# A change to a kernel

A Trainium2 kernel in Tile. Each change is traced through the code before it is run; then its result is given, and at the end why.

## The inputs

From the reference program:

~~~python
D_MODEL = 1024
BATCH = 1
SEQ = 1024
DEPTH = 2
DEC_BATCH = 8
DEC_SEQ = 16
PAST_LEN = 128
CHUNK = 64
EPS = 1e-6
Q_BLOCK = 128
MLA_HEADS = 6
MLA_Q_RANK = 256
MLA_KV_RANK = 128
MLA_NOPE = 64
MLA_ROPE = 32
MLA_V = 64
ROPE_BASE = 10000.0
GLA_HEADS = 4
GLA_DK = 64
GLA_DV = 64
GLA_GATE_RANK = 16
GLA_GATE_NORM = 16.0
CA_HEADS = 6
CA_DIM = 64
CA_BAND = 8
REL_CLIP = 128
D_FF = 4 * D_MODEL
MLA_W = MLA_HEADS * MLA_V
GLA_W = GLA_HEADS * GLA_DV
CA_W = CA_HEADS * CA_DIM
IN_SPLITS = (MLA_Q_RANK, MLA_KV_RANK, MLA_ROPE,
             GLA_HEADS * GLA_DK, GLA_HEADS * GLA_DK, GLA_W, GLA_GATE_RANK, GLA_W,
             CA_W, CA_W, CA_W)
D_IN = sum(IN_SPLITS)
kernel_name = "hybrid_streaming_mla_gla_chunkband_step"
f32 = jnp.float32
_first_inputs = setup_inputs
_narrow_inputs = setup_inputs
~~~

The reference program's inputs, by name, type and shape:

~~~text
x_prompt: float32 [1, 1024, 1024]
x_sample: float32 [8, 16, 1024]
cache_mla_ckv: float32 [2, 8, 128, 128]
cache_mla_krope: float32 [2, 8, 128, 32]
state_gla: float32 [2, 8, 4, 64, 64]
cache_ca_k: float32 [2, 8, 128, 6, 64]
cache_ca_v: float32 [2, 8, 128, 6, 64]
norm1: float32 [2, 1024]
w_in: float32 [2, 1024, 2608]
mla_q_norm: float32 [2, 256]
mla_w_qup: float32 [2, 256, 576]
mla_kv_norm: float32 [2, 128]
mla_w_kvup: float32 [2, 128, 768]
gla_w_gate2: float32 [2, 16, 256]
gla_gate_bias: float32 [2, 256]
gla_out_norm: float32 [2, 256]
ca_rel_bias: float32 [2, 257, 6]
w_out: float32 [2, 1024, 1024]
norm2: float32 [2, 1024]
w_up: float32 [2, 1024, 4096]
w_down: float32 [2, 4096, 1024]
final_norm: float32 [1024]
~~~

## The kernel

This version passes the check below. Parts that the changes do not touch are left out, as marked.

~~~python
from contextlib import ExitStack
import numpy as np
import concourse.bass as bass
import concourse.tile as tile
from concourse import mybir
from concourse.masks import make_identity
F32 = mybir.dt.float32
F32R = mybir.dt.float32r
U32 = mybir.dt.uint32
AF = mybir.ActivationFunctionType
ALU = mybir.AluOpType
AX = mybir.AxisListType
P = 128
DEPTH = 2
NP_ = 1024
NS = 128
NT = NP_ + NS
G = 384
NG = NT // G
KD = 8
EPS = 1e-6
NEG = -1.0e30
N_STREAM = 8
LEVELS = (32, 16, 8, 4, 2, 1)
MLA_SCALE2 = 96.0
SM_N1, SM_N2, SM_QN, SM_KVN, SM_GN, SM_GB = 0, 8, 16, 18, 19, 21
SM_W = 23
C_QL, C_CKV, C_MIX, C_GQ, C_GK, C_GO, C_CQ, C_CK, C_CV, C_GV = 0, 2, 3, 4, 6, 8, 10, 13, 16, 19
N_CH = 21
def body(ctx, tc, t):
    nc = tc.nc
    cpool = ctx.enter_context(tc.tile_pool(name="const", bufs=1))
    hpool = ctx.enter_context(tc.tile_pool(name="h", bufs=48))
    ppool = ctx.enter_context(tc.tile_pool(name="piece", bufs=8))
    wpool = ctx.enter_context(tc.tile_pool(name="wts", bufs=3))
    small = ctx.enter_context(tc.tile_pool(name="small", bufs=4))
    V, S, T, GP = nc.vector, nc.scalar, nc.tensor, nc.gpsimd
    uid = [0]
    NOSYNC = mybir.DependencyInfo(mybir.DependencyClass.NoSync, mybir.DependencyReason.SCHED_ONLY)
    def nm(s):
        uid[0] += 1
        return f"{s}_{uid[0]}"
    def mm(*a, **k):
        i = T.matmul(*a, **k).ins
        if infill[0]:
            while len(fq) > thr[0]:
                fq.pop(0)
            if len(fq) >= thr[0]:
                tc.add_manual_dep(i, fq.pop(0), NOSYNC, reason="order")
            fq.append(i.name)
    infill, fq = [False], []
    SQ_POOL = ((5, 7), (2, 5, 7))
    thr = [20]
    TH = (20, 16, 20, 16)
    def tr(out, in_, idn):
        T.transpose(out, in_, idn)
    def load(dst, src):
        nc.sync.dma_start(dst, src)
    def store(dst, src):
        nc.sync.dma_start(dst, src)
    def open_pool(stack, s):
        return stack.enter_context(tc.tile_pool(name=nm(s), bufs=1, reuse_waits="tile"))
    def hpc(s, dt=F32R):
        return hpool.tile([P, G], dt, tag="h", name=nm(s))
    def hset(s):
        return [(hpc(s + "H"), hpc(s + "L")) for _ in range(NG)]
    def piece(s, shape=None, dt=F32):
        return ppool.tile(list(shape) if shape else [P, G], dt, tag="p", name=nm(s))
    pstack = ExitStack()
    pcur = {}
    def banks(**bufs):
        pstack.close()
        pcur.clear()
        pcur.update(pool=pstack.enter_context(tc.tile_pool(name=nm("psum"), bufs=1, space=bass.MemoryType.PSUM,
                                                           reuse_waits="tile")), **bufs)
    def bank(tag, s):
        return pcur["pool"].tile([P, 512], F32, tag=tag, name=nm(s), bufs=pcur[tag])
    banks(d=6, nm=2)
    def sm(s, w=1, bufs=12):
        return small.tile([P, w], F32, tag=f"sm{w}", name=nm(s), bufs=bufs)
    S.preload_act_table_set("natural_log_exp_and_others")
    ident = cpool.tile([P, P], F32, name="ident")
    make_identity(nc, ident)
    onec = cpool.tile([P, 1], F32, name="onec")
    V.memset(onec, 1.0)
    hsel = cpool.tile([P, 2], F32, name="hsel")
# ... lines 87 to 89 left out
    rope = cpool.tile([P, NT], F32, name="rope")
    lmask = cpool.tile([P, 6, 64], F32, name="lmask")
    smask = cpool.tile([P, N_STREAM], F32, name="smask")
    fnorm = cpool.tile([P, KD], F32, name="fnorm")
    rm = cpool.tile([P, G + P], F32, name="rm")
# ... lines 95 to 97 left out
    cqbd = cpool.tile([P, N_STREAM, 32], F32, name="cqbd")
    GP.memset(cqbd.rearrange("p s k -> p (s k)"), 0.0)
    def sub_l(eng, lo, src, h):
        eng.tensor_tensor(lo, src, h.bitcast(F32), ALU.subtract)
    wextra, wturn = [None], [0]
    def wsplit(src, shape, name, eng=None):
        raw = wpool.tile([P] + shape, F32, tag="wr", name=nm(name + "r"), bufs=2)
        nc.sync.dma_start(raw, src)
        wturn[0] += 1
        pool, n = (wextra[0], 1) if wextra[0] is not None and wturn[0] % 3 == 0 else (wpool, 2)
        h = pool.tile([P] + shape, F32R, tag="wh", name=nm(name + "h"), bufs=n)
        lo = pool.tile([P] + shape, F32R, tag="wl", name=nm(name + "l"), bufs=n)
        S.activation(h, raw, AF.Copy)
        sub_l(eng or V, lo, raw, h)
        return h, lo
    def copy(o, i, scale=1.0):
        S.activation(o, i, AF.Copy, scale=scale)
    def gsl(g):
        return slice(g * G, (g + 1) * G)
    def inv_rms(srcs, width, scale=1.0, heads=1, pool=SQ_POOL):
        pt = bank("nm" if "nm" in pcur else "tp", "ms")
        accs = {}
        for i, c in enumerate(srcs):
            q = ppool.tile([P, G], F32, tag="q", name=nm("sq"), bufs=4)
# ... lines 122 to 150 left out
    def norm_group(xs, gains, hs, g, pool=SQ_POOL):
        r = inv_rms([x[:, gsl(g)] for x in xs], 1024.0, pool=pool)
        for c in range(KD):
            hs[c].append((hpc("hH"), hpc("hL")))
            f = piece("hf")
            V.scalar_tensor_tensor(f, xs[c][:, gsl(g)], gains[:, c:c + 1], r, ALU.mult, ALU.mult)
            copy(hs[c][g][0], f)
            sub_l(V if c % 2 else GP, hs[c][g][1], f, hs[c][g][0])
    def new_h():
        return [[] for _ in range(KD)]
    def dense3():
        return [bank("d", "z")[:, :G] for _ in range(3)]
    def mm_step(outs, w, r, first, last_):
        for i, (wi, ri) in enumerate(((0, 0), (0, 1), (1, 0))):
            for g, o in outs:
                mm(o, w[wi], r[g][ri], start=first and i == 0, stop=last_ and i == 2)
    STEP = 3 * 3 * 163
    xstack = ExitStack()
    xpool = open_pool(xstack, "x")
    xs = [xpool.tile([P, NT], F32, name=nm("x")) for _ in range(KD)]
    smls = [cpool.tile([P, SM_W], F32, name=f"smalls{l}") for l in range(DEPTH)]
    first = (C_CQ, C_CK, C_CV)
    def load_first(l, i):
        return wsplit(t["w_in"][l, first[i]], [KD, P], f"win{first[i]}", GP if i == l == 0 else V)
    wxstack = ExitStack()
    wextra[0] = open_pool(wxstack, "wx")
    ws = []
    for g in range(NG):
        for c in range(KD):
            load(xs[c][:, gsl(g)], t["x"][:, c, gsl(g)])
        if g == 0:
            load(smls[0], t["smalls"][0])
# ... lines 183 to 190 left out
    for l in range(DEPTH):
        sml = smls[l]
        gate2 = rope[32:48, l * 256:(l + 1) * 256]
        nc.sync.dma_start(gate2, t["gate2"][l])
        zs, osd = t["zs"][l], t["os"][l]
        xsrc = t["x"] if l == 0 else t["xspill"]
        emitted = set()
        def z_evac(ci, g, o):
            gs = gsl(g)
            z = piece("z")
            if ci == C_MIX:
                tm = piece("ropet")
                copy(z[0:64], o[0:64])
                V.tensor_tensor(z[64:96], o[96:128], rope[96:128, gs], ALU.mult)
                V.tensor_tensor(tm[64:96], o[64:96], rope[64:96, gs], ALU.mult)
                V.tensor_tensor(z[64:96], z[64:96], tm[64:96], ALU.add)
                store(t["o_kr"][l, :, gs], z[64:96])
                store(zs[ci, 0:96, gs], z[0:96])
                return
            copy(z, o, 0.125 if C_GQ <= ci < C_GK or C_CQ <= ci < C_CK else 1.0)
            if ci == C_CKV:
                r = inv_rms([z], 128.0)
                V.scalar_tensor_tensor(z, z, sml[:, SM_KVN:SM_KVN + 1], r, ALU.mult, ALU.mult)
                store(t["o_ckv"][l, :, gs], z)
                return
            if ci in (C_QL, C_QL + 1):
                qlat.append(z)
                if ci == C_QL:
                    return
                r = inv_rms(qlat, 256.0, MLA_SCALE2)
                for c in range(2):
                    V.scalar_tensor_tensor(qlat[c], qlat[c], sml[:, SM_QN + c:SM_QN + c + 1], r, ALU.mult, ALU.mult)
                    h, lo = hpc("qlH"), hpc("qlL")
                    copy(h, qlat[c])
                    sub_l(V if c else GP, lo, qlat[c], h)
                    qls[c].append((h, lo))
                qlat.clear()
                return
            store(zs[ci, :, gs], z)
            lo = max(gs.start, 512)
            if lo < gs.stop:
                if C_CK <= ci < C_CV:
                    store(t["o_ck"][l, ci - C_CK, :, lo - 512:gs.stop - 512], z[:, lo - gs.start:])
                if C_CV <= ci < C_GV:
                    store(t["o_cv"][l, ci - C_CV, :, lo - 512:gs.stop - 512], z[:, lo - gs.start:])
        def behind_norm(ws, put):
            for g in range(NG):
                for i, w in enumerate(ws):
                    o = bank("d", "z")[:, :G]
                    for k in range(KD):
                        mm_step([(g, o)], (w[0][:, k, :], w[1][:, k, :]), hs[k], k == 0, k == KD - 1)
                    put(i, g, o)
        qlat, qls = [], ([], [])
        order = (C_CQ + 1, C_CK + 1, C_CV + 1, C_CQ + 2, C_CK + 2, C_CV + 2, C_MIX, C_GQ, C_GK, C_GV, C_GO,
                 C_GQ + 1, C_GK + 1, C_GV + 1, C_GO + 1, C_CKV)
        def dense(o, w, r, n):
            for k in range(n):
                mm_step([(0, o)], (w[0][:, k, :], w[1][:, k, :]), [r(k)], k == 0, k == n - 1)
        weng = [GP]
        def in_filler():
            for ci in order:
                w = wsplit(t["w_in"][l, ci], [KD, P], f"win{ci}", weng[0])
                for g in range(NG):
                    o = bank("d", "z")[:, :G]
                    dense(o, w, lambda k: hs[k][g], KD)
                    z_evac(ci, g, o)
                    if g == NG - 1:
                        emitted.add(ci)
                    yield KD * STEP / 3
            ws = [wsplit(t["w_in"][l, C_QL + c], [KD, P], "winq", weng[0]) for c in range(2)]
            for g in range(NG):
                for c in range(2):
# ... lines 263 to 265 left out
                    yield KD * STEP / 3
                if g == 1 and 0 in done:
                    os1[0] = load_o(KOUT, 0)
            emitted.update((C_QL, C_QL + 1))
        hs = new_h()
        for g in range(NG):
            with tc.high_priority(offset=100):
                norm_group(xs, sml[:, SM_N1:SM_N1 + 8], hs, g, ((), ()) if l == g == 0 else SQ_POOL)
        if l > 0:
            for c in range(KD):
# ... lines 276 to 280 left out
        def first_put(i, g, o):
            z_evac(first[i], g, o)
# ... lines 283 to 288 left out
        def ensure(*cis):
            while any(c not in emitted for c in cis):
                next(filler[0])
        def drive(primary, pc, fc):
            pd = fd = 0.0
            while True:
                if filler[0] is not None and fd / fc < pd / pc:
                    try:
                        infill[0] = True
                        c = next(filler[0])
                        infill[0] = False
                        if c is not None:
                            fd += c
                            continue
                    except StopIteration:
                        infill[0] = False
                        filler[0] = None
                try:
# ... lines 307 to 310 left out
        def drain():
            if filler[0] is not None:
                for _ in filler[0]:
                    pass
            filler[0] = None
        def merge(*gens):
            gens = list(gens)
            while gens:
                for x in list(gens):
                    try:
                        yield next(x)
                    except StopIteration:
                        gens.remove(x)
        def attention(unit_iter, ap, wmax, ny, lag):
            state = {}
            def s_step(u, a):
                W = u.nk(a) * P
                halves = [(0, W)] if W <= 512 else [(0, W // 2), (W // 2, W)]
                sc = [bank("s", "s") for _ in halves]
                u.scores(a, sc, halves, W)
                u.mask(a, sc, W)
                n = len(halves)
                ng, ss = sm("ng", n), sm("ss", n)
                for x, (lo, hi) in enumerate(halves):
                    V.tensor_reduce(ng[:, x:x + 1], sc[x][:, :hi - lo], AX.X, ALU.max, negate=True)
                if n > 1:
                    V.tensor_tensor(ng[:, 0:1], ng[:, 0:1], ng[:, 1:2], ALU.min)
                pr = ap.tile([P, wmax], F32, tag="P", name=nm("P"), bufs=lag + 1)
                for x, (lo, hi) in enumerate(halves):
                    S.activation(pr[:, lo:hi], sc[x][:, :hi - lo], AF.Exp, bias=ng[:, 0:1], accum_out=ss[:, x:x + 1])
                if n > 1:
                    V.tensor_tensor(ss[:, 0:1], ss[:, 0:1], ss[:, 1:2], ALU.add)
                V.reciprocal(ss[:, 0:1], ss[:, 0:1])
                V.tensor_scalar(pr[:, :W], pr[:, :W], ss[:, 0:1], None, ALU.mult)
                return pr
            def t_step(u, a, pr):
                if a == 0:
# ... lines 348 to 350 left out
                    for x in range(0, n, 4):
                        u.pt.append([ap.tile([P, ny if x else 4, 256], F32R, tag=f"PT{x // 4}{y}", name=nm("PT"), bufs=1 if x else 2)
                                     for y in range(2)])
                    for aa in range(2):
                        for j in range(n):
                            if not (u.j0(aa) <= lo + j < u.j0(aa) + u.nk(aa)):
                                for q in u.pt[j // 4]:
                                    GP.memset(q[:, j % 4, aa * P:(aa + 1) * P].bitcast(F32), 0.0)
                base = u.j0(a) - u.jlo
                j = 0
                while j < u.nk(a):
                    x = (base + j) // 4
                    n = min(u.nk(a) - j, 4 * (x + 1) - (base + j))
# ... lines 364 to 366 left out
                    s0 = (base + j) % 4
                    hh, ll = (q[:, s0:s0 + n, a * P:(a + 1) * P] for q in u.pt[x])
                    tv = tp[:, :n * P].rearrange("p (j k) -> p j k", k=P)
                    copy(hh, tv)
                    sub_l(V, ll, tv, hh)
                    j += n
                    yield n * 109
            def pv_step(u):
                po = bank("pv", "pv")
                for w in range(2):
                    for j in range(u.nj):
                        mm(po[:, :256], u.v(u.jlo + j), u.pt[j // 4][w][:, j % 4, :],
                           start=(w == 0 and j == 0), stop=(w == 1 and j == u.nj - 1))
                hr, br = (slice(0, 64), slice(64, 128)) if u.h == 0 else (slice(64, 128), slice(0, 64))
                tm = piece("ob", [P, 256])
                copy(tm[hr], po[br, :256])
                if isinstance(u.npass, float):
                    tn = piece("ob", [P, 256])
                    copy(tn[hr], po[hr, :256])
                    GP.tensor_tensor(tm[hr], tn[hr], tm[hr], ALU.add)
                else:
                    V.tensor_tensor(tm[hr], po[hr, :256], tm[hr], ALU.add)
                store(osd[u.ochunk, hr, 256 * u.I:256 * u.I + 256], tm[hr])
                done.add(("pv", u.ochunk, u.h, u.I))
            todo = []
            pend = None
            for u in unit_iter:
                for a in range(2):
                    todo.append((u, a, s_step(u, a)))
                    yield u.nk(a) * P * u.npass / 2.4
                    if pend is not None:
                        pv_step(pend)
                        yield pend.nj * 218
                        pend = None
                    if len(todo) > lag:
                        yield from t_step(*todo[0])
                        if todo[0][1] == 1:
                            pend = todo[0][0]
                        todo.pop(0)
            while todo:
                if pend is not None:
                    pv_step(pend)
                    yield pend.nj * 218
                    pend = None
                yield from t_step(*todo[0])
                if todo[0][1] == 1:
                    pend = todo[0][0]
                todo.pop(0)
            pv_step(pend)
            yield pend.nj * 218
        def v_split(dst, src):
            sv = src.rearrange("p n (h d) -> p n h d", d=64)
            copy(dst[:, :, 0::3, :], sv)
            sub_l(V, dst[:, :, 1:3, :], sv, dst[:, :, 0::3, :])
        class CaUnit:
            npass = 3
            def __init__(u, pr, h, I):
                u.p, u.h, u.I, u.ochunk = pr, h, I, 5 + pr.p
            def j0(u, a):
                return max(0, 2 * u.I + a - 4)
            def nk(u, a):
                return 2 * u.I + a + 1 - u.j0(a)
            def scores(u, a, sc, halves, W):
                i = 2 * u.I + a
                hr = slice(64 * u.h, 64 * u.h + 64)
                qs, c0 = slice(i * P, (i + 1) * P), u.j0(a) * P
                for x, (lo, hi) in enumerate(halves):
                    hi = max(hi, 256)
                    ks = slice(c0 + lo, c0 + hi)
                    o = sc[x][:, :hi - lo]
                    mm(o, u.p.qH[hr, qs], u.p.kH[hr, ks], start=True, stop=False)
                    mm(o, u.p.qH[hr, qs], u.p.kL[hr, ks], start=False, stop=False)
                    mm(o, u.p.qL[hr, qs], u.p.kH[hr, ks], start=False, stop=True)
            def mask(u, a, sc, W):
                i = 2 * u.I + a
                n = min(256, W)
                near = sc[0][:, W - n:W] if W <= 512 else sc[1][:, W // 2 - n:W // 2]
                V.tensor_tensor(near, near, u.p.nb[:, u.h, 256 - n:256], ALU.add)
                if i >= 4:
                    V.memset(sc[0][64:128, 0:64], NEG)
            def v(u, j):
                return u.p.v[j // 4][:, j % 4, 2 * u.h:2 * u.h + 2, :].rearrange("p a d -> p (a d)")
        b0 = cpool.tile([P, 6], F32, name=f"b0_{l}", tag="b0")
        sbias = cpool.tile([96, 144], F32, name=f"sbias_{l}", tag="sbias")
        class CaPair:
            pass
        def ca_setup(p, ap):
            ensure(C_CQ + p, C_CK + p, C_CV + p)
            c = CaPair()
            c.p = p
            c.nb = ap.tile([P, 2, 256], F32, tag="nb", name=nm("nb"), bufs=2)
            load(c.nb, t["nbias"][l][:, 2 * p:2 * p + 2, :])
            if p == 0:
                load(b0, t["bias0"][l])
                load(sbias, t["sbias"][l])
            V.tensor_tensor(c.nb, c.nb, b0[:, 2 * p:2 * p + 2, None].to_broadcast([P, 2, 256]), ALU.subtract)
            V.memset(c.nb[0:64, :, 192:256], NEG)
            c.qH, c.qL, c.kH, c.kL = (ap.tile([P, NP_], F32R, tag="hl", name=nm(n), bufs=6)
                                      for n in ("qH", "qL", "kH", "kL"))
            c.kc = ap.tile([P, N_STREAM, 144], F32, tag="kc", name=nm("kc"))
            load(c.kc[:, :, 0:128], t["ca_kT"][l, p])
            for g in range(NG):
                lo, hi = g * G, min(NP_, (g + 1) * G)
                for ci, hh, ll in ((C_CQ, c.qH, c.qL), (C_CK, c.kH, c.kL)):
                    f = piece("cf")
                    load(f, zs[ci + p, :, gsl(g)])
                    copy(hh[:, lo:hi], f[:, 0:hi - lo])
                    sub_l(GP, ll[:, lo:hi], f[:, 0:hi - lo], hh[:, lo:hi])
                    if g == 2 and ci == C_CK:
                        GP.tensor_copy(c.kc[:, :, 128:144], f[:, 256:384].rearrange("p (s i) -> p s i", i=16))
                    elif g == 2:
                        for h in range(2):
                            hr = slice(64 * h, 64 * h + 64)
                            GP.tensor_copy(cqbd[hr, :, 16 * h:16 * h + 16],
                                           f[hr, 256:384].rearrange("p (s i) -> p s i", i=16))
            return c
        def ca_setup2(c, ap, box):
            p = c.p
            c.v = [ap.tile([P, 4, 4, 64], F32R, tag="v", name=nm("cvhl"), bufs=3) for _ in range(2)]
            for g in range(NG):
                f = piece("cvf")
                load(f, zs[C_CV + p, :, gsl(g)])
                tp = bank("tp", "cvt")
                for j in range(3):
                    tr(tp[:, j * P:(j + 1) * P], f[:, j * P:(j + 1) * P], ident)
                tv = tp[:, :G].rearrange("p (n k) -> p n k", k=P)
                for lo, hi, dst in (((0, 3, (0, 0)),), ((0, 1, (0, 3)), (1, 3, (1, 0))), ((0, 2, (1, 2)),))[g]:
                    x, y = dst
                    v_split(c.v[x][:, y:y + hi - lo], tv[:, lo:hi])
                if g == 2:
                    copy(box["vs"][:, p, :], tp[:, 256:384])
                yield 330
            r3 = slice(32 * p, 32 * p + 32)
            for s0 in range(0, N_STREAM, 3):
                n = min(3, N_STREAM - s0)
                pt = bank("pv", "cass")
                for j in range(n):
                    mm(pt[r3, j * 144:(j + 1) * 144], cqbd[:, s0 + j, :], c.kc[:, s0 + j, :], start=True, stop=True)
                copy(box["scs"][r3, s0:s0 + n, :], pt[r3, :n * 144].rearrange("p (s k) -> p s k", k=144))
                yield n * 245
        def ca_stream(box):
            with ExitStack() as stack:
                ap = open_pool(stack, "ca")
                c = ca_setup(0, ap)
                yield 10
                yield from ca_setup2(c, ap, box)
                for p in range(3):
                    nxt = []
                    def units():
                        for I in range(4):
                            for h in range(2):
                                if I == 3 and h == 1 and p < 2:
                                    nxt.append(ca_setup(p + 1, ap))
                                yield CaUnit(c, h, I)
                    if p < 2:
                        yield from attention(units(), ap, 5 * P, 2, 3)
                    else:
                        yield from merge(attention(units(), ap, 5 * P, 2, 3), ca_sample(ap, box))
                    if p < 2:
                        c = nxt[0]
                        yield from ca_setup2(c, ap, box)
        def sample_softmax(sc):
            mx = sm("smx", N_STREAM, 4)
            V.tensor_reduce(mx[:96], sc, AX.X, ALU.max)
            V.tensor_tensor(sc, sc, mx[:96, :, None].to_broadcast([96, N_STREAM, 144]), ALU.subtract)
            S.activation(sc, sc, AF.Exp)
            V.tensor_reduce(mx[:96], sc, AX.X, ALU.add)
            V.reciprocal(mx[:96], mx[:96])
            V.tensor_tensor(sc, sc, mx[:96, :, None].to_broadcast([96, N_STREAM, 144]), ALU.mult)
        def sample_pt(pnew, pc, pn, sc):
            GP.memset(pnew, 0.0)
            for s in range(N_STREAM):
                GP.tensor_copy(pnew[:, s, 16 * s:16 * s + 16], sc[:, s, 128:144])
            yield 1000
            for dst, src in ((pc, sc), (pn, pnew)):
                for a in (0, 4):
                    pt = bank("tp", "spt")
                    for j in range(4):
                        tr(pt[:, j * 96:(j + 1) * 96], src[:, a + j, 0:128], ident[:96, :96])
                    copy(dst[:, a:a + 4, :], pt[:, :384].rearrange("p (j k) -> p j k", k=96))
                    yield 400
        def ca_sample(ap, cbox):
            scs = cbox["scs"]
            V.tensor_tensor(scs, scs, sbias[:, None, :].to_broadcast([96, N_STREAM, 144]), ALU.add)
            sample_softmax(scs)
            yield 1500
            pnew = ap.tile([96, N_STREAM, P], F32, tag="hl", name=nm("pnew"), bufs=6)
            pc = ap.tile([P, N_STREAM, 96], F32, tag="kc", name=nm("ptc"))
            pn = ap.tile([P, N_STREAM, 96], F32, tag="v", name=nm("ptn"), bufs=3)
            yield from sample_pt(pnew, pc, pn, scs)
            for hp in range(3):
                vc = ap.tile([P, N_STREAM, P], F32, tag="hl", name=nm("vc"), bufs=6)
                load(vc, t["ca_v"][l, hp])
                yield 500
                po = bank("pv", "caso")
                for h in range(2):
                    hr = slice(64 * h, 64 * h + 64)
                    hd = 2 * hp + h
                    for s in range(N_STREAM):
                        mm(po[hr, 16 * s:16 * s + 16], vc[:, s, hr], pc[:, s, hd * 16:hd * 16 + 16],
                           start=(s == 0), stop=False)
                    mm(po[hr, :P], cbox["vs"][:, hp, hr], pn[:, :, hd * 16:hd * 16 + 16], start=False, stop=True)
                    yield 1100
                o = piece("ocs", [P, P])
                copy(o, po[:, :P])
                store(osd[5 + hp, :, NP_:NT], o)
        class GlaUnit:
            pass
        def gla_prep(p, g, gp):
            ensure(C_MIX, C_GQ + p, C_GK + p, C_GV + p, C_GO + p)
            u = GlaUnit()
            u.p, u.g = p, g
            gs = gsl(g)
            mix = piece("mix", [48, G])[32:48]
            load(mix, zs[C_MIX, 0:16, gs])
            gx = gp.tile([P, 3, G], F32, tag="gx", name=nm("gx"), bufs=3)
            u.gq, u.gk, u.b = gx[:, 0], gx[:, 1], gx[:, 2]
            load(u.gq, zs[C_GQ + p, :, gs])
            load(u.gk, zs[C_GK + p, :, gs])
            pt = bank("tp", "gate")
            mm(pt[:, :G], gate2[:, p * P:(p + 1) * P], mix, start=True, stop=True)
            bias = sml[:, SM_GB + p:SM_GB + p + 1]
            az = piece("az")
            la = piece("la")
            S.activation(az, pt[:, :G], AF.Abs, bias=bias)
            V.tensor_scalar(la, pt[:, :G], bias, 0.0, ALU.add, ALU.min)
            S.activation(az, az, AF.Exp, scale=-1.0)
            S.activation(az, az, AF.Ln, bias=onec)
            V.tensor_tensor(la, la, az, ALU.subtract)
            V.tensor_tensor_scan(u.b, rm[:, P:P + G] if g == 2 else rm[:, 0:G], la, 0.0, ALU.mult, ALU.add)
            yield 640
            qk = piece("qk")
            GP.tensor_tensor(qk, u.gq, u.gk, ALU.mult)
            u.ga = gp.tile([P, 9, P], F32, tag="ga", name=nm("ga"), bufs=3)
            pd = bank("tp", "diag")
            for j in range(3):
                mm(pd[:, 2 * j:2 * j + 2], qk[:, j * P:(j + 1) * P], hsel, start=True, stop=True)
            d6 = sm("d6", 6)
            copy(d6, pd[:, 0:6])
            for j in range(6):
                S.activation(u.ga[:, j, :], ident, AF.Copy, scale=d6[:, j:j + 1])
            units.append(u)
            yield 640
        units, turn = [], [0]
        def gla_levels(u, gp, mq):
            g = u.g
            for li, s in enumerate(LEVELS):
                nt = 2 if g == 2 and s >= 16 else 3
                w = nt * P
                M = gp.tile([P, G], F32, tag="M", name=nm("M"), bufs=3)
# ... lines 617 to 626 left out
                for h in range(2):
                    hr = slice(64 * h, 64 * h + 64)
                    (GP if h else V).tensor_tensor(q2[hr, h, :w // 2].rearrange("p (n s) -> p n s", s=s),
                                                   mv[hr, :, 1, :], qv[hr, :, 1, :], ALU.mult)
                lv = bank("lv", "lev")
                for j in range(nt):
                    mm(lv[:, j * P:(j + 1) * P], M[:, j * P:(j + 1) * P], q2[:, :, j * 64:(j + 1) * 64],
                       start=True, stop=True)
                o = u.ga[:, 0:2 * nt, :].rearrange("p j (n t s) -> p j n t s", t=2, s=s)[:, :, :, 1, :]
                src = lv[:, :nt * P].rearrange("p (j n s) -> p j n s", j=2 * nt, s=s)
# ... lines 637 to 639 left out
        def gla_out(u, gp, kz, st, sbox):
            p, g = u.p, u.g
            gs = gsl(g)
            ntp = 2 if g == 2 else 3
            vT = piece("gvT")
            load(vT, zs[C_GV + p, :, gs])
            gd = gp.tile([P, 3, G], F32, tag="gd", name=nm("gd"), bufs=2)
            ge = gp.tile([P, 2, G], F32, tag="ge", name=nm("ge"), bufs=2)
            D, kp, qe = gd[:, 0], gd[:, 1], gd[:, 2]
            og, e = ge[:, 0], ge[:, 1]
            for lo, hi, w in ((0, ntp * P, 64),) + (((256, 384, 16),) if g == 2 else ()):
                n = (hi - lo) // w
                bv = u.b[:, lo:hi].rearrange("p (n s) -> p n s", s=w)
                kv = kp[:, lo:hi].rearrange("p (n s) -> p n s", s=w)
                GP.tensor_tensor(kv, bv[:, :, w - 1:w].to_broadcast([P, n, w]), bv, ALU.subtract)
            S.activation(D, u.b, AF.Exp, scale=0.0625)
# ... lines 656 to 667 left out
            for c in range(2):
                rows = slice(64 * c, 64 * c + 64)
                copy(kz[rows, :ntp, c, :], tp[rows, :ntp * P].rearrange("p (j n) -> p j n", n=P))
            if g == 2:
# ... lines 672 to 676 left out
            for c in range(2 * ntp):
                mm(up_(c), kz[:, c // 2, c % 2, :], gv[:, c // 2, :], start=True, stop=True)
            yield 2 * ntp * 213
            po = bank("pv", "glao")
            for j in range(3):
                for h in range(2):
                    mm(po[64 * h:64 * h + 64, j * P:(j + 1) * P], gv[:, j, 64 * h:64 * h + 64], u.ga[:, 2 * j + h, :],
                       start=(j == 0), stop=False)
            yield 6 * 213
            slot = lambda c: (6 * g + c) % 7
            for c in range(2 * ntp):
                for h in range(2):
                    hr = slice(64 * h, 64 * h + 64)
                    V.scalar_tensor_tensor(st[hr, slot(c + 1), hr], st[hr, slot(c), hr],
                                           D[hr, c * 64 + 63:c * 64 + 64], up_(c)[hr, hr], ALU.mult, ALU.add)
                yield 150
            for c in range(2 * ntp):
                mm(po[:, c * 64:c * 64 + 64], st[:, slot(c), :], qe[:, c * 64:c * 64 + 64], start=False,
                   stop=(g < 2 and c == 5))
            yield 2 * ntp * 213
            if g == 2:
                for h in range(2):
                    hr = slice(64 * h, 64 * h + 64)
                    store(t["o_pst"][l, p, hr, :], st[hr, slot(4), hr])
                s0 = sbox[0]
                for s in range(N_STREAM):
                    mm(po[:, 256 + 16 * s:272 + 16 * s], s0[:, s, :], qe[:, 256 + 16 * s:272 + 16 * s],
                       start=False, stop=(s == N_STREAM - 1))
                vx = gp.tile([P, 2, N_STREAM, 64], F32, tag="vx", name=nm("vx"))
                s1 = gp.tile([P, N_STREAM, 64], F32, tag="s1", name=nm("s1"), bufs=1)
                pu = bank("tp", "Us")
                for h in range(2):
                    hr = slice(64 * h, 64 * h + 64)
                    GP.tensor_tensor(vx[:, h], smask[:, :, None].to_broadcast([P, N_STREAM, 64]),
                                     gv[:, 2, None, hr].to_broadcast([P, N_STREAM, 64]), ALU.mult)
                    mm(pu[hr, :], kst[:, hr], vx[:, h].rearrange("p s v -> p (s v)"), start=True, stop=True)
                    dl = D[hr, 256:384].rearrange("p (s i) -> p s i", i=16)[:, :, 15:16]
                    GP.tensor_tensor(s1[hr], s0[hr, :, hr], dl.to_broadcast([64, N_STREAM, 64]), ALU.mult)
                    V.tensor_tensor(s1[hr], pu[hr, :].rearrange("p (s v) -> p s v", v=64), s1[hr], ALU.add)
                store(t["o_sst"][l, p], s1)
                yield 2500
            copy(og, po[:, :G])
            gout = piece("gout")
            load(gout, zs[C_GO + p, :, gs])
            S.activation(e, gout, AF.Exp, scale=-1.0)
            S.activation(e, e, AF.Ln, bias=onec)
            S.activation(e, e, AF.Exp, scale=-1.0)
            GP.tensor_tensor(e, e, gout, ALU.mult)
            r = inv_rms([og], 64.0, heads=2)
            V.scalar_tensor_tensor(og, og, sml[:, SM_GN + p:SM_GN + p + 1], r, ALU.mult, ALU.mult)
            V.tensor_tensor(og, og, e, ALU.mult)
            store(osd[3 + p, :, gs], og)
            if p == 1:
                done.add(g)
            yield 640
        def gla_stream():
            with ExitStack() as stack:
                yield from gla_units(open_pool(stack, "gla"))
        def gla_units(gp):
            todo = [(p, g) for g in range(NG) for p in range(2)]
            mq = [gp.tile([P, 2, 192], F32, name=nm("mq")) for _ in range(3)]
            kz = [gp.tile([P, 3, 2, P], F32, name=nm("kz")) for _ in range(2)]
# ... lines 739 to 742 left out
            sbd = [gp.tile([P, 7, P], F32, name=nm("sbd")) for _ in range(2)]
            for x in sbd:
                GP.memset(x.rearrange("p a k -> p (a k)"), 0.0)
            yield from gla_prep(*todo[0], gp)
            yield from merge(gla_levels(units[0], gp, mq), gla_prep(*todo[1], gp))
            for n, (p, g) in enumerate(todo):
                sbox = []
                if g == 2:
                    s0 = gp.tile([P, N_STREAM, P], F32, tag="s0", name=nm("s0"), bufs=2)
                    load(s0, t["state"][l, p])
                    sbox.append(s0)
                gens = [gla_out(units[n], gp, kz[n % 2], sbd[p], sbox)]
                if n + 1 < len(todo):
                    gens.append(gla_levels(units[n + 1], gp, mq))
                if n + 2 < len(todo):
                    gens.append(gla_prep(*todo[n + 2], gp))
                yield from merge(*gens)
        class MlaUnit:
            npass = 3.0
            def __init__(u, pr, h, I):
                u.p, u.h, u.I, u.ochunk = pr, h, I, pr.p
            def j0(u, a):
                return 0
            def nk(u, a):
                return 2 * u.I + a + 1
            def scores(u, a, sc, halves, W):
                i = 2 * u.I + a
                qH, qL = (x[0:96, (i % 3) * P:(i % 3 + 1) * P] for x in u.p.q[u.h][i // 3])
                kH, kL = u.p.k[u.h]
                for x, (lo, hi) in enumerate(halves):
                    hi = max(hi, 256)
                    o = sc[x][:, :hi - lo]
                    mm(o, qH, kH[0:96, lo:hi], start=True, stop=False)
                    mm(o, qH, kL[0:96, lo:hi], start=False, stop=False)
                    mm(o, qL, kH[0:96, lo:hi], start=False, stop=True)
            def mask(u, a, sc, W):
                if W <= 512:
                    V.memset(sc[0][0:64, W - 64:W], NEG)
                else:
                    V.memset(sc[1][0:64, W // 2 - 64:W // 2], NEG)
            def v(u, j):
                return u.p.v[j // 4][:, j % 4, 2 * u.h:2 * u.h + 2, :].rearrange("p a d -> p (a d)")
        mla = {}
        def mla_setup():
            ckv = [hpc("ckv", F32) for _ in range(NG)]
            chl = hset("ckv")
            for g in range(NG):
                load(ckv[g], t["o_ckv"][l, :, gsl(g)])
                copy(chl[g][0], ckv[g])
                sub_l(V, chl[g][1], ckv[g], chl[g][0])
            wv = hpc("wv", F32)
            load(wv, t["kvup"][l][:, G:2 * G])
# ... lines 795 to 802 left out
        def mla_keys(mp):
            ks = [[mp.tile([P, NP_], F32R, name=nm("k")) for _ in range(2)] for _ in range(2)]
            for g in range(NG):
                lo, hi = g * G, min(NP_, (g + 1) * G)
                kr = piece("krf")
                load(kr[64:96], zs[C_MIX, 64:96, gsl(g)])
                for kH, kL in ks:
                    copy(kH[64:96, lo:hi], kr[64:96, 0:hi - lo])
                    sub_l(V, kL[64:96, lo:hi], kr[64:96, 0:hi - lo], kH[64:96, lo:hi])
            mla["ks"] = ks
# ... lines 813 to 860 left out
        def mla_values(c, mp, x):
            c.v.append(mp.tile([P, 4, 4, 64], F32R, tag="v", name=nm("mvhl"), bufs=3))
            if True:
                o = bank("d", "mv")
                for j in range(4):
                    tt = 4 * x + j
                    mm(o[:, j * P:(j + 1) * P], mla["ckv"][tt // 3][:, tt % 3 * P:(tt % 3 + 1) * P],
                       mla["wv"][:, c.p * P:(c.p + 1) * P], start=True, stop=True)
                v_split(c.v[x], o.rearrange("p (n k) -> p n k", k=P))
                yield 4 * 213
        def run(gen):
            for _ in gen:
                pass
        def mla_stream(mp):
# ... lines 875 to 880 left out
            extra = []
            def units():
                for p in range(3):
                    c = pairs[p]
                    for h in range(2):
                        for I in range(4):
                            u = MlaUnit(c, h, I)
                            if I == 1 and h == 0:
                                run(mla_values(c, mp, 1))
                            if I == 1 and (p, h) != (2, 1):
                                nh = 2 * p + h + 1
                                if nh % 2 == 0:
                                    extra.append(mla_values(pairs[nh // 2], mp, 0))
                                extra.append(mla_head(pairs[nh // 2], nh))
                            if I == 0:
                                while extra:
                                    run(extra.pop(0))
                            yield u
# ... lines 899 to 907 left out
        def mla_sample(sp):
            kcm = sp.tile([P, N_STREAM, 144], F32, name=nm("kcm"))
            krc = sp.tile([P, N_STREAM, 144], F32, name=nm("krc"))
# ... lines 911 to 915 left out
            kct = sp.tile([P, N_STREAM, P], F32, name=nm("kct"))
            load(kct, t["mla_ckv"][l])
            yield 500
            scs = sp.tile([96, N_STREAM, 144], F32, name=nm("scm"))
# ... lines 920 to 935 left out
            pnew = sp.tile([96, N_STREAM, P], F32, name=nm("pnew"))
            pc = sp.tile([P, N_STREAM, 96], F32, name=nm("ptc"))
            pn = sp.tile([P, N_STREAM, 96], F32, name=nm("ptn"))
            yield from sample_pt(pnew, pc, pn, scs)
            ut = sp.tile([P, 6, P], F32, name=nm("ut"))
# ... lines 941 to 958 left out
        KMLA = range(3)
        def load_o(ks, g):
            hl = []
            for k in ks:
                f = piece("of")
                load(f, osd[k, :, gsl(g)])
                o = hpc("oH"), hpc("oL")
                copy(o[0], f)
                sub_l(V if k % 2 else GP, o[1], f, o[0])
                hl.append(o)
            return hl
        KOUT = range(3, KD)
        os1 = {}
        def out_proj(ks, gs, src, put):
            n = len(ks)
            for m in range(KD):
                w = wsplit(t["w_out"][l, m][:, ks[0]:ks[0] + n, :], [n, P], "wo1", GP)
                for g in gs:
                    xo = piece("xo")
                    load(xo, src[:, m, gsl(g)])
                    o = bank("d", "z")[:, :G]
                    dense(o, w, lambda k: os1[g][k], n)
                    put(m, g, o, xo)
                    yield STEP / 3 * n
        done = set()
        def put_part(m, g, o, xo):
            V.tensor_tensor(xo, o, xo, ALU.add)
            store(t["xpart"][:, m, gsl(g)], xo)
        def all_filler():
# ... lines 988 to 999 left out
            for k in KMLA:
                raw = wpool.tile([P, KD, P], F32, tag="wr", name=nm("wor"), bufs=2)
# ... lines 1002 to 1018 left out
        def ca_stage():
            with ExitStack() as outer:
                op = open_pool(outer, "cao")
                box = dict(scs=op.tile([96, N_STREAM, 144], F32, name=nm("scs")),
                           vs=op.tile([P, 3, P], F32, name=nm("cvs")))
                yield from ca_stream(box)
# ... lines 1025 to 1039 left out
        xs = [xpool.tile([P, NT], F32, name=nm("x")) for _ in range(KD)]
        banks(d=4, tp=2, pv=2)
        def out_last(gs):
            for m in range(KD):
                for g in gs:
                    xo = piece("xo")
                    load(xo, t["xpart"][:, m, gsl(g)])
                    o = bank("d", "z")[:, :G]
                    for i in range(len(KMLA)):
                        mm_step([(0, o)], [wo[i][y][m // 3][:, m % 3, :] for y in range(2)], [os2[g][i]],
                                i == 0, i == len(KMLA) - 1)
                    V.tensor_tensor(xs[m][:, gsl(g)], o, xo, ALU.add)
                    yield STEP
# ... lines 1053 to 1069 left out
        def u_evac(u, g, o):
            uh, ul = u[g]
            r = piece("relu")
            S.activation(r, o, AF.Relu)
            S.activation(uh, r, AF.Square)
            GP.tensor_tensor(r, r, r, ALU.mult)
            sub_l(V, ul, r, uh)
        def new_u():
            return [tuple(upool.tile([P, G], F32R, tag="u", name=nm("u"), bufs=24) for _ in range(2)) for _ in range(NG)]
        def up(f):
            w = wsplit(t["w_up"][l, f], [KD, P], "wup")
            u = new_u()
            outs = list(enumerate(dense3()))
            for k in range(KD):
                mm_step(outs, (w[0][:, k, :], w[1][:, k, :]), hs[k], k == 0, k == KD - 1)
            for g, o in outs:
                u_evac(u, g, o)
            return u
        def down(fb, us):
            for half in range(2):
                w = wsplit(t["w_down"][l, fb, half], [2, 512], "wdn")
                for m in range(4):
                    outs = list(enumerate(dense3()))
                    for k in range(2):
                        mm_step(outs, (w[0][:, k, m * P:(m + 1) * P], w[1][:, k, m * P:(m + 1) * P]), us[k],
                                k == 0, k == 1)
                    x = xs[half * 4 + m]
                    for g, o in outs:
                        V.tensor_tensor(x[:, gsl(g)], o, x[:, gsl(g)], ALU.add)
        def down_last(fb, us):
            ws = [wsplit(t["w_down"][l, fb, half], [2, 512], "wdn") for half in range(2)]
            for g in range(NG):
                for m in range(8):
                    o = bank("d", "z")[:, :G]
                    w = ws[m // 4]
                    c = slice((m % 4) * P, (m % 4 + 1) * P)
                    for k in range(2):
                        mm_step([(g, o)], (w[0][:, k, c], w[1][:, k, c]), us[k], k == 0, k == 1)
                    V.tensor_tensor(xs[m][:, gsl(g)], o, xs[m][:, gsl(g)], ALU.add)
# ... lines 1109 to 1112 left out
        nxt = us3[2]
# ... lines 1114 to 1139 left out
def host_inputs(i):
    a = {k: np.asarray(v) for k, v in i.items()}
    L = DEPTH
# ... lines 1143 to 1184 left out
    pos = np.concatenate([np.arange(1024), np.tile(128 + np.arange(16), 8)]).astype(np.float32)
# ... lines 1186 to 1196 left out
OUTS = {
# ... lines 1198 to 1200 left out
def build(arrays):
# ... lines 1202 to 1204 left out
    for k, v in arrays.items():
        feeds[f"in_{k}_dram"] = v
        t[k] = nc.dram_tensor(f"in_{k}_dram", v.shape, F32, kind="ExternalInput").ap()
    for i, (k, shape) in enumerate(OUTS.items()):
        t[k] = nc.dram_tensor(f"out_{i}_dram", shape, F32, kind="ExternalOutput").ap()
    for k, shape in (("xspill", (P, KD, NT)), ("xpart", (P, KD, NT)), ("zs", (DEPTH, N_CH, P, NT)),
                     ("os", (DEPTH, KD, P, NT))):
        t[k] = nc.dram_tensor(f"{k}_dram", shape, F32, kind="Internal").ap()
# ... lines 1213 to 1230 left out
def kernel(**inputs):
    from concourse.bass_utils import run_bass_kernel_spmd as _run
    nc, feeds = build(host_inputs(inputs))
    r = _run(nc, [feeds], core_ids=[0])
    return host_outputs([r.results[0][f"out_{i}_dram"] for i in range(len(OUTS))])
~~~

## The check

Each version is built for the chip and then run in the instruction-level simulator with its race detector on. The run must end, and the outputs must be finite and agree with the reference within bounds. A version can fail by a data race, a semaphore race, a deadlock, NaN or inf, wrong values, a read of memory that it has not written, or a refusal by the build. The simulator fills memory that was never written with NaN and refuses most reads of bytes that still belong to an earlier tile. Tile gives a tile its slot at its first write; tiles of one tag take their slots in the order in which the code first writes them, while other ready work may be reordered; a deadlock over slots is found when the kernel is built. The race detector takes semaphore waits and drains, with what follows from them, as order. Queue order serves between TensorE's matmuls and transposes, except in the row-tile case below; on another engine it does not order a compute instruction's write after an earlier compute instruction's read, whatever the distance. It also counts as data races, when nothing orders them, two engines on one PSUM bank and 32-partition quadrant, reads included; two matmuls from different row tiles of one tiling mode into one bank and quadrant; and two Pool instructions in which different Q7 cores both read or both write the same 16 partitions, the cores being counted from each operand's start partition. A wait on an engine's compute instruction covers its earlier compute instructions. Most reads of SBUF or PSUM bytes last written under another tensor's name are refused, padding included.

## Change 1, to the kernel above

~~~diff
--- before.py
+++ after.py
@@ -419,7 +419,7 @@
             copy(dst[:, :, 0::3, :], sv)
             sub_l(V, dst[:, :, 1:3, :], sv, dst[:, :, 0::3, :])
         class CaUnit:
-            npass = 3
+            npass = 2
             def __init__(u, pr, h, I):
                 u.p, u.h, u.I, u.ochunk = pr, h, I, 5 + pr.p
             def j0(u, a):
@@ -428,15 +428,14 @@
                 return 2 * u.I + a + 1 - u.j0(a)
             def scores(u, a, sc, halves, W):
                 i = 2 * u.I + a
-                hr = slice(64 * u.h, 64 * u.h + 64)
+                qH, qL, kS = u.p.heads[u.h]
                 qs, c0 = slice(i * P, (i + 1) * P), u.j0(a) * P
                 for x, (lo, hi) in enumerate(halves):
                     hi = max(hi, 256)
                     ks = slice(c0 + lo, c0 + hi)
                     o = sc[x][:, :hi - lo]
-                    mm(o, u.p.qH[hr, qs], u.p.kH[hr, ks], start=True, stop=False)
-                    mm(o, u.p.qH[hr, qs], u.p.kL[hr, ks], start=False, stop=False)
-                    mm(o, u.p.qL[hr, qs], u.p.kH[hr, ks], start=False, stop=True)
+                    mm(o, qH[:, qs], kS[:, ks], start=True, stop=False)
+                    mm(o, qL[:, qs], kS[:, ks], start=False, stop=True)
             def mask(u, a, sc, W):
                 i = 2 * u.I + a
                 n = min(256, W)
@@ -453,7 +452,7 @@
         def ca_setup(p, ap):
             ensure(C_CQ + p, C_CK + p, C_CV + p)
             c = CaPair()
-            c.p = p
+            c.p, c.heads = p, {}
             c.nb = ap.tile([P, 2, 256], F32, tag="nb", name=nm("nb"), bufs=2)
             load(c.nb, t["nbias"][l][:, 2 * p:2 * p + 2, :])
             if p == 0:
@@ -461,25 +460,31 @@
                 load(sbias, t["sbias"][l])
             V.tensor_tensor(c.nb, c.nb, b0[:, 2 * p:2 * p + 2, None].to_broadcast([P, 2, 256]), ALU.subtract)
             V.memset(c.nb[0:64, :, 192:256], NEG)
-            c.qH, c.qL, c.kH, c.kL = (ap.tile([P, NP_], F32R, tag="hl", name=nm(n), bufs=6)
-                                      for n in ("qH", "qL", "kH", "kL"))
             c.kc = ap.tile([P, N_STREAM, 144], F32, tag="kc", name=nm("kc"))
             load(c.kc[:, :, 0:128], t["ca_kT"][l, p])
+            return c
+        def ca_head(c, h, ap):
+            qH, qL, kS = (ap.tile([P, NP_], F32R, tag="hl", name=nm(n), bufs=6) for n in ("qH", "qL", "kS"))
+            hr = slice(64 * h, 64 * h + 64)
             for g in range(NG):
                 lo, hi = g * G, min(NP_, (g + 1) * G)
-                for ci, hh, ll in ((C_CQ, c.qH, c.qL), (C_CK, c.kH, c.kL)):
+                w = hi - lo
+                for ci in (C_CQ, C_CK):
                     f = piece("cf")
-                    load(f, zs[ci + p, :, gsl(g)])
-                    copy(hh[:, lo:hi], f[:, 0:hi - lo])
-                    sub_l(GP, ll[:, lo:hi], f[:, 0:hi - lo], hh[:, lo:hi])
-                    if g == 2 and ci == C_CK:
-                        GP.tensor_copy(c.kc[:, :, 128:144], f[:, 256:384].rearrange("p (s i) -> p s i", i=16))
-                    elif g == 2:
-                        for h in range(2):
-                            hr = slice(64 * h, 64 * h + 64)
+                    for y in range(2):
+                        load(f[64 * y:64 * y + 64], zs[ci + c.p, hr, gsl(g)])
+                    if ci == C_CQ:
+                        copy(qH[:, lo:hi], f[:, 0:w])
+                        sub_l(GP, qL[:, lo:hi], f[:, 0:w], qH[:, lo:hi])
+                        if g == 2:
                             GP.tensor_copy(cqbd[hr, :, 16 * h:16 * h + 16],
                                            f[hr, 256:384].rearrange("p (s i) -> p s i", i=16))
-            return c
+                    else:
+                        copy(kS[:, lo:hi], f[:, 0:w])
+                        sub_l(GP, kS[64:128, lo:hi], f[64:128, 0:w], kS[64:128, lo:hi])
+                        if g == 2:
+                            GP.tensor_copy(c.kc[hr, :, 128:144], f[hr, 256:384].rearrange("p (s i) -> p s i", i=16))
+            c.heads[h] = qH, qL, kS
         def ca_setup2(c, ap, box):
             p = c.p
             c.v = [ap.tile([P, 4, 4, 64], F32R, tag="v", name=nm("cvhl"), bufs=3) for _ in range(2)]
@@ -496,6 +501,8 @@
                 if g == 2:
                     copy(box["vs"][:, p, :], tp[:, 256:384])
                 yield 330
+        def ca_scores(c, box):
+            p = c.p
             r3 = slice(32 * p, 32 * p + 32)
             for s0 in range(0, N_STREAM, 3):
                 n = min(3, N_STREAM - s0)
@@ -503,20 +510,25 @@
                 for j in range(n):
                     mm(pt[r3, j * 144:(j + 1) * 144], cqbd[:, s0 + j, :], c.kc[:, s0 + j, :], start=True, stop=True)
                 copy(box["scs"][r3, s0:s0 + n, :], pt[r3, :n * 144].rearrange("p (s k) -> p s k", k=144))
-                yield n * 245
         def ca_stream(box):
             with ExitStack() as stack:
                 ap = open_pool(stack, "ca")
                 c = ca_setup(0, ap)
+                ca_head(c, 0, ap)
                 yield 10
                 yield from ca_setup2(c, ap, box)
                 for p in range(3):
                     nxt = []
                     def units():
-                        for I in range(4):
-                            for h in range(2):
-                                if I == 3 and h == 1 and p < 2:
+                        for h in range(2):
+                            for I in range(4):
+                                if I == 2 and h == 0:
+                                    ca_head(c, 1, ap)
+                                if I == 1 and h == 1:
+                                    ca_scores(c, box)
+                                if I == 2 and h == 1 and p < 2:
                                     nxt.append(ca_setup(p + 1, ap))
+                                    ca_head(nxt[0], 0, ap)
                                 yield CaUnit(c, h, I)
                     if p < 2:
                         yield from attention(units(), ap, 5 * P, 2, 3)
~~~

### Trace

1. The diff, hunk by hunk.
- `CaUnit.npass` 3 -> 2: a pacing number for yields.
- `CaUnit.scores`: two matmuls per half on `qH, qL, kS = u.p.heads[u.h]`, 128 contraction rows; banks of tag `s`.
- `ca_setup`: keeps `nb`, `b0`, `sbias`, `kc` and its cache load, and no longer allocates q/k.
- `ca_head(c, h, ap)`: three `hl` tiles per head, pieces `cf`, writes into `cqbd` and into `kc[hr, :, 128:144]`.
- `ca_setup2` is cut in two: the part with `cqbd` and `kc` matmuls becomes `ca_scores`, using banks of tag `pv` and `box["scs"]`; its yield is gone.
- `ca_stream`: unit order is now head-major; `ca_head(c, 1)` at h=0, I=2; `ca_scores` at h=1, I=1; the next pair's setup at h=1, I=2. The line `merge(attention(...), ca_sample(ap, box))` for p=2 stays.

2. `npass`. `pv_step` tests `isinstance(u.npass, float)`; 2 is an int just as 3 was, so the branch is the same. Only yield sizes change, and `drive` uses those for interleaving.

3. Arithmetic of `scores`. `for y in range(2): load(f[64*y:64*y+64], zs[ci + c.p, hr, gsl(g)])` puts the head's 64 rows in both halves. For q, `qH` and `qL` hold the high and low parts twice. For k, `copy(kS[:, lo:hi], ...)` writes the high part in all 128 rows, then `sub_l(GP, kS[64:128...], f[64:128...], kS[64:128...])` replaces the lower half in place by f minus high. So qH against kS gives qH·kH + qH·kL, and qL against kS gives qL·kH + qL·kL. That is the former sum plus a tiny term. Groups reach columns 0-383, 384-767, 768-1023, so w is 384, 384, 256, and all 1024 columns are written before the scores. The values are right.

4. Operand legality in `ca_head`. All inputs and outputs of each Pool subtract start at partition 0 or at 64 together; `cqbd[hr...]` and `f[hr...]` agree in start, and so do `kc[hr...]` and `f[hr...]`. No PSUM operand goes to Pool. Closed by those slices.

5. Slots of `hl`, six, for the first pairs. Pair 0 head 0 takes three, pair 0 head 1 takes three at h=0, I=2. At h=1, I=2 of pair 0, pair 1 head 0 needs three. Does a later instruction still read pair 0 head 0? Its readers are `u.scores` of the four h=0 units, all emitted in `s_step` before the first h=1 unit. Pair 1 head 1 then follows the h=1 units of pair 0. No later reader is left over.

6. `cqbd` and `kc` for p=0 and p=1. `ca_scores(c, box)` is written at h=1, I=1; the next pair's `ca_setup` (new `kc`, one slot since the pool has bufs=1) and `ca_head(nxt[0], 0)` come at h=1, I=2. Both halves of `kc` columns 128:144 are filled by then: head 0 earlier, head 1 at h=0, I=2. The order is right for these two pairs.

7. Pair 2. Where does `ca_scores` fall relative to `ca_sample`? Before the change the score matmuls were in `ca_setup2`, run to its end before `merge`. Now they are inside `units()`, consumed by `attention`, which `merge` alternates with `ca_sample` one step at a time.
Attention's steps: unit (h0,I0) a=0 is step 1, a=1 step 2, (h0,I1) a=0 step 3, a=1 step 4; thereafter each `s_step` comes with at least one `t_step` yield, plus `pv_step` yields. Reaching (h1,I1) takes ten `s_step` yields, at least seven `t_step` yields and several `pv_step` yields: more than 20 steps.
`ca_sample` yields 1 (softmax) + 1 + 4 (`sample_pt`) + 3 x 3 = 15 times. So the whole of `ca_sample` is written before `ca_scores` of pair 2.

8. First consequence. `V.tensor_tensor(scs, scs, sbias...)` touches all 96 rows of `scs`. Rows 64:96 are written by `r3 = slice(32 * p, ...)` with p=2 only, which comes later in the code. Printed lines show no other writer of those rows. If it got to run, this would be a read of unwritten memory.

9. Second consequence, slots. `pc = ap.tile(..., tag="kc")` in `ca_sample`, with one slot. It needs pair 2's `c.kc` released, and Tile's release depends on all accessors of the tile. Those accessors include the head 1 copy `GP.tensor_copy(c.kc[hr, :, 128:144], ...)` and the matmuls of `ca_scores`. So the first `copy(dst[:, a:a + 4, :], ...)` into `pc` waits for the `ca_scores` matmuls of pair 2. Can those go ahead, since other ready work may be reordered?

10. What `ca_scores` needs. `pt = bank("pv", "cass")` is a tile of tag `pv`. Earlier in the code, under the same tag, stands `po = bank("pv", "caso")` in `ca_sample`, three times. Tiles of one tag are first written in code order, so `cass` cannot be written until `caso` has had its first write. That first write is `mm(po[hr, ...], vc[:, s, hr], pc[:, s, ...], ...)`, which reads `pc`. `pc` cannot be written until `kc` is released, and `kc` is not released until the `cass` matmuls have run.
The cycle: `cass` after `caso`, `caso` after `pc`, `pc` after `kc`'s release, the release after `cass`. No bank count breaks it: it rests on tag order, not on the number of `pv` banks. The banks line for this stage is left out and is not needed.

11. A side cycle agrees. The `spt` banks of tag `tp` hold transposes for `pc` until the blocked copies; attention's `t_step` uses banks whose allocation line is left out, so this one is not counted on.

12. Is there an escape, such as `ca_sample` being delayed? `merge` calls `next` on each generator in turn, and nothing in `ca_sample` waits for `ca_scores`; its yields are unconditional. The filler's `drive` decides only when the merged stream moves on, not the alternation inside it. `vc` and `pnew` on `hl` add pressure but do not alter the cycle.

13. Weighing. The changed mathematics and the first two pairs hold. For pair 2 two faults exist: the early read of `scs` rows 64:96, which would show only in the simulator, and the slot cycle between `kc`/`pc` and the `pv` banks. The cycle exists on every schedule and is found when the kernel is built, before any run. The forecast is a deadlock at build, with the unwritten read of step 8 as the second choice.

Verdict before the run: it deadlocks (chance of passing: 3 in 100).

### Result

The version deadlocked.

~~~text
DeadlockException: Deadlock detected!
Tile PT_679_3342 (needed by I-3348, InstMemset from kernel.py::358) is waiting for a slot of tag 'PT00' of pool 'ca_154' (bufs=2); all of that tag's slots are held by PT_612_2955, PT_648_3145.
Tile PT_704_3481 (needed by I-3483, InstMemset from kernel.py::358) is waiting for a slot of tag 'PT10' of pool 'ca_154' (bufs=1); all of that tag's slots are held by PT_681_3344.
Tile PT_680_3343 (needed by I-3349, InstMemset from kernel.py::358) is waiting for a slot of tag 'PT01' of pool 'ca_154' (bufs=2); all of that tag's slots are held by PT_613_2956, PT_649_3146.
Tile PT_705_3482 (needed by I-3484, InstMemset from kernel.py::358) is waiting for a slot of tag 'PT11' of pool 'ca_154' (bufs=1); all of that tag's slots are held by PT_682_3345.
Tile ptp_614_2959 (needed by I-2960, InstMatmult from kernel.py::56) is waiting for a slot of tag 'tp' of pool 'psum_150' (bufs=2); all of that tag's slots are held by spt_604_2904, spt_609_2921.
Tile ptc_593_2848 (needed by I-2909, InstActivation from kernel.py::114) is waiting for a slot of tag 'kc' of pool 'ca_154' (bufs=1); all of that tag's slots are held by kc_501_2381.
Tile s_633_3036 (needed by I-3038, InstMatmult from kernel.py::44) is waiting for a slot of tag 's' of pool 'psum_150' (bufs=2); all of that tag's slots are held by s_625_3004, s_626_3005.
Tile P_629_3017 (needed by I-3018, InstActivation from kernel.py::340) is waiting for a slot of tag 'P' of pool 'ca_154' (bufs=4); all of that tag's slots are held by P_586_2824, P_591_2843, P_603_2900, P_608_2917.
Tile kS_618_2971 (needed by I-2980, InstActivation from kernel.py::114) is waiting for a slot of tag 'hl' of pool 'ca_154' (bufs=6); all of that tag's slots are held by kS_504_2385, pnew_592_2847, qH_502_2383, qH_616_2969, qL_503_2384, qL_617_2970.
[cut]
~~~

## Trying a fix

Steps 7, 9 and 10 found this: ptc_593_2848 wants the one 'kc' slot that kc_501_2381 keeps until pair 2's later ca_scores. The 'hl' line adds pnew_592_2847, which precedes kS_618_2971. The repair must start ca_sample after ca_scores, when head 0's three tiles are also finished.

~~~diff
--- before.py
+++ after.py
@@ -511,4 +511,5 @@
                     mm(pt[r3, j * 144:(j + 1) * 144], cqbd[:, s0 + j, :], c.kc[:, s0 + j, :], start=True, stop=True)
                 copy(box["scs"][r3, s0:s0 + n, :], pt[r3, :n * 144].rearrange("p (s k) -> p s k", k=144))
+            box["scored"] = p
         def ca_stream(box):
             with ExitStack() as stack:
@@ -559,4 +560,6 @@
                     yield 400
         def ca_sample(ap, cbox):
+            while cbox.get("scored") != 2:
+                yield 0
             scs = cbox["scs"]
             V.tensor_tensor(scs, scs, sbias[:, None, :].to_broadcast([96, N_STREAM, 144]), ALU.add)
~~~

All 96 rows of scs and the last use of kc now precede ca_sample. Its pnew and first two vc tiles take head 0's three hl slots; the third vc follows pnew's last read. Held caso banks still alternate with attention's pv banks as before, with a likely unchanged pv count. Zero yields leave the pacing sums alone. The remaining risk is a race or a left-out use that the build fault hid. Chance of passing: 83 in 100.

The patched version passed the check.

The pass confirms that starting `ca_sample` after pair 2's `ca_scores` cures the fault; the patched version was not run on a chip. The new order is what `scs` and `kc` need; the instructions of `ca_sample` now come after those of the earlier part of pair 2's attention in the order of writing. "Zero yields leave the pacing sums alone" and the `pv` count rest on left-out lines, and the pass does not prove either one.

## Why change 1 failed

By the check's rule, tiles of one tag are first written in the order in which the code writes them. Under Tile, a tile that takes over a slot also waits for every use of the old one. A wait on work written later therefore closes a cycle when that work must itself come after the waiting work, as it must here through the "pv" tag. Before the change `ca_setup2` wrote pair 2's score matmuls to their end ahead of the `merge`, so for the one "kc" slot `ca_sample` waited only on work written before it.

On a chip. The build stops while the instructions are being ordered, so no program exists and nothing reaches a chip.

The trace in hindsight. The forecast was right. Steps 7, 9 and 10 decided it and hold; step 7's "more than 20" attention yields recount to 23, against 15 in `ca_sample`. The message settles step 9 by name, and the doubt in step 11 too: attention's transposes do wait on "tp", held by two `spt` banks, although that allocation line is left out. Step 10's "pv" wait is not in the printed part. The read in step 8, of `scs` rows 64:96 before pair 2 writes them, was not run. The patched version lacks it, since `ca_sample` goes on only when `cbox.get("scored")` is 2.

To carry over. When work is moved from before a merge of two generators into one of them, count the yields up to it against those of the other, and check two things: whether the other reads data that the moved work has yet to write, and whether it needs a slot whose old tile the moved work still uses while the moved work must itself wait for the other.
